# A change to a kernel

A Trainium2 kernel in Tile for eight cores. Each change is traced through the code before it is run; then its result is given, and at the end why.

## The inputs

From the reference program:

~~~python
D_MODEL = 1024
BATCH = 1
SEQ = 256
DEPTH = 2
HEAD_DIM = 64
H_A = 4
H_B = 4
H_C = 8
D_MIX = (H_A + H_B + H_C) * HEAD_DIM
IDX_HEADS = 8
IDX_DIM = 64
TOPK_MAX = 256
DILATIONS = ((128, 1), (512, 4), (2048, 16))
Q_BLOCK = 128
D_FF = 2816
N_MOD = 9
IN_COLS = 3 * D_MIX + IDX_HEADS * IDX_DIM + IDX_DIM + IDX_HEADS
EPS = 1e-6
kernel_name = 'hybrid_dsa_stickbreak_dilated_macaron_adaln'
_drawn_inputs = setup_float32
def setup_float32(seed: int = 0) -> dict:
    key = jax.random.key(0)
    ks = jax.random.split(key, 24)
    f32 = jnp.float32
    L, D = DEPTH, D_MODEL
    def nrm(k, shape, scale):
        return jax.random.normal(k, shape, f32) * scale
    def gain(k, shape):
        return 1.0 + 0.05 * jax.random.normal(k, shape, f32)
    return {
        'x': nrm(ks[0], (BATCH, SEQ, D), 1.0),
        'c': nrm(ks[1], (BATCH, D), 1.0),
        'w_ada': nrm(ks[2], (L, D, N_MOD * D), 0.5 * D ** -0.5),
        'b_ada': nrm(ks[3], (L, N_MOD * D), 0.02),
        'norm_ffn1': gain(ks[4], (L, D)),
        'w_gate1': nrm(ks[5], (L, D, D_FF), D ** -0.5),
        'w_up1': nrm(ks[6], (L, D, D_FF), D ** -0.5),
        'w_down1': nrm(ks[7], (L, D_FF, D), D_FF ** -0.5),
        'norm_mix': gain(ks[8], (L, D)),
        'w_in': nrm(ks[9], (L, D, IN_COLS), D ** -0.5),
        'qn_a': gain(ks[10], (L, HEAD_DIM)),
        'kn_a': gain(ks[11], (L, HEAD_DIM)),
        'qn_c': gain(ks[12], (L, HEAD_DIM)),
        'kn_c': gain(ks[13], (L, HEAD_DIM)),
        'g_out': gain(ks[14], (L, D_MIX)),
        'w_out': nrm(ks[15], (L, D_MIX, D), D_MIX ** -0.5),
        'norm_ffn2': gain(ks[16], (L, D)),
        'w_gate2': nrm(ks[17], (L, D, D_FF), D ** -0.5),
        'w_up2': nrm(ks[18], (L, D, D_FF), D ** -0.5),
        'w_down2': nrm(ks[19], (L, D_FF, D), D_FF ** -0.5),
    }
def setup_float32(seed=0):
    import zlib
    import numpy as np
    out = dict(_drawn_inputs(seed))
    spreads = {}
    factors = {'norm_ffn1': 3.479,
     'qn_a': 6.543,
     'kn_a': 7.548,
     'qn_c': 5.5,
     'kn_c': 6.939,
     'norm_ffn2': 4.286}
    for name, (base, spread) in spreads.items():
        noise = np.random.default_rng([zlib.crc32(name.encode()), seed]).standard_normal(out[name].shape)
        drawn = base * np.exp(spread * noise) if base else spread * noise
        out[name] = jnp.asarray(drawn.astype(out[name].dtype))
    for name, factor in factors.items():
        out[name] = (out[name] * factor).astype(out[name].dtype)
    return out
def setup_inputs():
    return {k: jnp.asarray(v).astype(jnp.bfloat16) for k, v in setup_float32(0).items()}
~~~

## The kernel

This version passes the check below. Parts that the changes do not touch are left out, as marked.

~~~python
import contextlib
import numpy as np
import concourse.bass as bass
from concourse import mybir
BF = mybir.dt.bfloat16
H16 = mybir.dt.float16
F32 = mybir.dt.float32
I32 = mybir.dt.int32
ALU = mybir.AluOpType
ACT = mybir.ActivationFunctionType
AX = mybir.AxisListType
# ... lines 12 to 17 stand in the diff
    return {
        "x": (None, None, CORES),
# ... lines 20 to 32 left out
def _consts():
# ... lines 34 to 53 left out
    bc = np.zeros((8, 128, 384), np.float32)
# ... lines 55 to 77 left out
def _body(tc, ins, out):
    nc = tc.nc
    pid = nc.partition_id()
    hf = pid % 2
    hd = pid // 2
    cn = {k: nc.inline_tensor(v, name="c_" + k) for k, v in _consts().items()}
    with contextlib.ExitStack() as es:
        pool = es.enter_context(tc.sbuf_pool(name="sb", bufs=1))
        rot = es.enter_context(tc.sbuf_pool(name="rot", bufs=1))
        ps = es.enter_context(tc.psum_pool(name="ps", bufs=1))
        def mm_tile(shape, dt=F32, name="mm"):
            return ps.tile(shape, dt, name=name, tag="mm", bufs=6)
        def sm_tile(shape, dt=F32, name="sm"):
            return ps.tile(shape, dt, name=name, tag="sm", bufs=2)
        def tmp(shape, dt, name, bufs=1):
# ... lines 93 to 184 stand in the diff
        blk = load_const("blk", [128, 2], cn["blk"][:, :], F32)
        hmask = load_const("hmask", [128, 2], cn["hmask"][bass.ds(pid, 1)].rearrange("o p f -> (o p) f"), F32)
        idxmask = load_const("idxmask", [128, 256], cn["idxmask"][bass.ds(hf, 1)].rearrange("o p f -> (o p) f"), F32)
# ... lines 188 to 194 stand in the diff
        nc.vector.memset(phalf[:], -0.5)
        gsc = pool.tile([128, 3], F32, name="gsc")
        nc.vector.memset(gsc[:], 0.5)
# ... lines 198 to 218 stand in the diff
                inc = cc.remote_dma_broadcast_einops(dst, src, remote_sem=recv, **kw)
                cc.wait_inc(recv, inc, acquire=[dst])
        def gather(dst, src, stream):
# ... lines 222 to 224 left out
        md = {l: pool.tile([128, 9], F32, name=f"md{l}") for l in range(2)}
        gain = {l: pool.tile([128, 3], F32, name=f"gain{l}") for l in range(2)}
        gates = {l: pool.tile([128, 3], F32, name=f"gate{l}") for l in range(2)}
        def mods_send(l, ms, name):
            nm = len(ms)
            p = sm_tile([128, nm, 8], name="pm" + name)
            for i, m in enumerate(ms):
                for b in range(8):
                    mm(p[:, i, b:b + 1], lhsT=ada[l][:, m * 1024 + b * 128:m * 1024 + b * 128 + 128], rhs=cond[:], start=True, stop=True)
            ms_ = pool.tile([128, 8, nm], F32, name="ms" + name)
            nc.scalar.copy(ms_[:], p[:].rearrange("p m b -> p b m"))
            mr = pool.tile([128, 8, nm], F32, name="mr" + name)
            a2a(mr[:], ms_[:], "M")
            return mr
        def mods_recv(l, mr, nm, name, spans):
            red = pool.tile([128, nm], F32, name="red" + name)
            nc.vector.tensor_reduce(out=red[:], in_=mr[:].rearrange("p r m -> p m r"), axis=AX.X, op=ALU.add)
            o = 0
            for a, b in spans:
                nc.vector.tensor_add(md[l][:, a:b], red[:, o:o + b - a], colt[:, l * 9 + a:l * 9 + b])
                o += b - a
# ... lines 246 to 254 stand in the diff
            nc.tensor.transpose(xp[:, h * 128:(h + 1) * 128], x0[:, h, :], identb[:])
        for h in range(2):
            nc.vector.tensor_copy(xT[h][:], xp[:, h * 128:(h + 1) * 128])
        PW = 132
        def x_first(l, s, h):
            pay = tmp([128, PW], H16, "pay", 4)
            sq = tmp([128, 128], F32, "sq", 2)
            nc.scalar.activation(sq[:], xT[h][:], ACT.Square)
            nc.vector.tensor_scalar(out=pay[:, 0:128], in0=xT[h][:], scalar1=gain[l][:, s:s + 1], scalar2=None, op0=ALU.mult)
            if s == 0:
                nc.vector.tensor_copy(pay[:, 128:130], md[l][:, 0:4:3])
            else:
                nc.vector.tensor_copy(pay[:, 128:130], md[l][:, 3 * s:3 * s + 1].to_broadcast([128, 2]))
            return pay, sq
        def x_send(ctx, h, rcv):
            pay, sq = ctx
            st = sm_tile([128, 1], name="st")
            mm(st[:], lhsT=sq[:], rhs=cst[:], start=True, stop=True)
            nc.vector.tensor_scalar(out=pay[:, 130:132].bitcast(F32), in0=st[:], scalar1=EPS / 8, scalar2=None, op0=ALU.add)
            gather(rcv[:, h].bitcast(I32), pay[:].bitcast(I32), "AB"[h])
        def new_rcv(l, s):
# ... lines 276 to 282 stand in the diff
            rb = [None, None]
            def r_first(h):
                ms = tmp([128, 1], F32, "msf", 2)
                nc.vector.tensor_reduce(out=ms[:], in_=rcv[:, h, :, 130:132].bitcast(F32).rearrange("p k c -> p c k"), axis=AX.X, op=ALU.add)
# ... lines 287 to 292 stand in the diff
                first = None
                for q, w in enumerate((wg, wu)):
                    for j in range(8):
                        x = mm(p[0:n, q, :], lhsT=w[:, j, o:o + n], rhs=rcv[:, h, j, 0:129], start=(j == 0), stop=(j == 7))
                        first = first or x
                if rc is not None:
                    rp = sm_tile([128, 128], name="rp")
                    mm(rp[:], lhsT=rc[:].to_broadcast([128, 128]), rhs=identf[:], start=True, stop=True)
                    rb[h] = tmp([128, 128], F32, "rbf", 2)
                    nc.scalar.copy(rb[h][:], rp[:])
# ... lines 303 to 315 stand in the diff
                    for r in range(8):
                        mm(p[r // 4][:, r % 4, :], lhsT=d[0:n, b, r * 128:(r + 1) * 128], rhs=hid[h][0:n, b, :],
# ... lines 318 to 324 left out
            def finish(h, rs):
# ... lines 326 to 336 left out
                nl, ns, nr = nxt
                box = []
                def a():
# ... lines 340 to 343 left out
                    box.append(x_first(nl, ns, h))
                def b():
# ... lines 346 to 364 stand in the diff
                post()
            fA[0]()
            fB = finish(1, down(1))
            fA[1]()
            return fB
# ... lines 370 to 391 stand in the diff
                ms[h] = tmp([128, 1], F32, "ms", 2)
                nc.vector.tensor_reduce(out=ms[h][:], in_=rm[:, h, :, 130:132].bitcast(F32).rearrange("p k c -> p c k"), axis=AX.X, op=ALU.add)
                rc[h] = tmp([128, 1], F32, "rc", 2)
# ... lines 395 to 399 left out
            def spread(h):
                rp = sm_tile([128, 256], name="rp2")
                mm(rp[0:1, 128:256], lhsT=rinv[h][:], rhs=identf[:], start=True, stop=False, skip_group_check=True)
                mm(rp[:, 0:128], lhsT=rc[h][:].to_broadcast([128, 128]), rhs=identf[:], start=True, stop=True, skip_group_check=True)
                nc.scalar.copy(rrow[:, hs[h]], rp[0:1, 128:256])
                nc.scalar.copy(rbq[:, hs[h]], rp[:, 0:128])
# ... lines 406 to 413 stand in the diff
            def proj_v(h):
                for j in range(8):
                    mm(pv[:, h, :], lhsT=rm[:, h, j, 0:128], rhs=th[:, j, 256:448], start=(h == 0 and j == 0), stop=False, skip_group_check=True)
            def rank1(dst, lhsT, rhs):
                mm(dst, lhsT=lhsT, rhs=rhs, start=False, stop=True, skip_group_check=True)
            KK = tmp([128, 256], H16, "KK")
            ki2 = tmp([128, 256], H16, "ki2")
            Q1 = tmp([128, 256], H16, "Q1")
            K1 = tmp([128, 256], H16, "K1")
            V = tmp([128, 2, 192], H16, "V")
            def evac_kk(h):
                nc.vector.tensor_mul(KK[:, hs[h]], pkk[:, hs[h]], rbq[:, hs[h]])
# ... lines 426 to 434 stand in the diff
                nv = tmp([128, 4], F32, "nv", 2)
                nc.vector.tensor_scalar(out=nv[:], in0=pn[:], scalar1=1.0 / 64, scalar2=e2[h][:], op0=ALU.mult, op1=ALU.add)
                nr = tmp([128, 4], F32, "nr", 2)
                nc.gpsimd.tensor_tensor(out=nr[:], in0=nv[:], in1=phalf[:, 0:4], op=ALU.pow)
                return nr
            def norm2(h, nr):
                nk2 = tmp([128, 4, 64], F32, "nk2", 2)
                nc.scalar.copy(nk2[:], nr[:].unsqueeze(2).to_broadcast([128, 4, 64]))
                pnb = sm_tile([128, 2, 128], name="pnb")
                for q in range(2):
                    mm(pnb[:, q, :], lhsT=nk2[:, 2 * q:2 * q + 2, :].rearrange("p a b -> p (a b)"), rhs=identf[:], start=True, stop=True)
                nb = tmp([128, 2, 128], F32, "nb", 2)
# ... lines 447 to 460 stand in the diff
            pv = mm_tile([128, 2, 192], name="pv")
            proj_v(0)
            rank1(pkk[:, hs[0]], br[:, 512:640], rrow[:, hs[0]])
            for q in range(2):
# ... lines 465 to 507 stand in the diff
                for g in range(2):
                    for q in range(2):
                        ksrc = (ki2 if q == 0 else KK)[64 * q:64 * q + 64, :]
# ... lines 511 to 521 stand in the diff
                    m8 = tmp([128, 8], F32, "m8", 2)
                    nc.vector.max(out=m8[:], in_=wk[:])
                    yield m8
# ... lines 525 to 530 left out
            def step(n):
                r = None
# ... lines 533 to 582 stand in the diff
            pc = tmp([128, 384], H16, "pc")
            dg = tmp([128, 3, 128], H16, "dg")
            QB = ((0, 128), (128, 256))
# ... lines 586 to 605 stand in the diff
            nc.vector.tensor_tensor_reduce(out=la2[:], in0=pa[:], in1=mb[:], scale=-1.0, scalar=3.0e38, op0=ALU.add, op1=ALU.min, accum_out=mx[:, 2:3])
            pct = mm_tile([128, 3, 128], name="pct")
# ... lines 608 to 619 stand in the diff
            nc.scalar.activation(pac[:], la2[:], ACT.Exp, bias=mx[:, 2:3], scale=-1.0, accum_out=lsum[:, 2:3])
            nc.vector.reciprocal(rls[:, 2:3], lsum[:, 2:3])
            nc.vector.tensor_scalar(out=dg[:, 2, :], in0=ident16[:], scalar1=rls[:, 2:3], scalar2=None, op0=ALU.mult)
# ... lines 623 to 628 left out
            for b in range(2):
                mm(pocq[:, 1, :], lhsT=ptc[:, 1 + b, :], rhs=V[:, b, 128:192], start=(b == 0), stop=(b == 1))
# ... lines 631 to 638 stand in the diff
            for h in range(2):
                nc.scalar.activation(sqo[:], pocq[:, h, :], ACT.Square, scale=512.0 ** -0.5, accum_out=sto[:, h:h + 1])
# ... lines 641 to 661 left out
            ro = tmp([128, 6], F32, "ro")
            warm(4)
            pyc = mm_tile([128, 2, 128], name="pyc")
            pyb = mm_tile([128, 2, 128], name="pyb")
            for h in range(2):
                for k in range(8):
                    mm(pyc[:, h, :], lhsT=oc[0:64, k, hs[h]], rhs=wo[l][0:64, k, :], start=(k == 0), stop=(k == 7))
                    if k % 2 == 0:
                        mm(pyb[:, h, :], lhsT=oc[64:128, k + h, 0:128], rhs=wo[l][64:128, 4 + k // 2, :], start=(k == 0), stop=(k == 6))
            nc.vector.tensor_reduce(out=so[:, 0:4], in_=oc[:, :, 256:264].bitcast(F32).rearrange("p k c -> p c k"), axis=AX.X, op=ALU.add)
# ... lines 672 to 687 stand in the diff
                for g in range(2):
                    mm(pyt[h][:], lhsT=y3[h][:, g, :], rhs=ident16[:], start=(g == 0), stop=False)
# ... lines 690 to 699 stand in the diff
        rcv = new_rcv(0, 0)
        ctx = [x_first(0, 0, h) for h in range(2)]
        for h in range(2):
            x_send(ctx[h], h, rcv)
        warm(5)
        fin = pool.tile([128, 2, 8, 128], BF, name="fin")
# ... lines 706 to 756 stand in the diff
~~~

## The check

Each version is built for the chip and then run in the instruction-level simulator with its race detector on. The run must end, and the outputs must be finite and agree with the reference within bounds. A version can fail by a data race, a semaphore race, a deadlock, NaN or inf, wrong values, a read of memory that it has not written, or a refusal by the build. The simulator fills memory that was never written with NaN and refuses most reads of bytes that still belong to an earlier tile. Tile gives a tile its slot at its first write; tiles of one tag take their slots in the order in which the code first writes them, while other ready work may be reordered; a deadlock over slots is found when the kernel is built.

## Change 1, to the kernel above

~~~diff
--- before.py
+++ after.py
@@ -12,6 +12,7 @@
 GROUPS = [list(range(8))]
 CORES = ("core_a", "core_b", "hbm")
 NEG = -1.0e30
+DEPTH = 4
 EPS = 1e-6
 MB = [(0, 128), (128, 128), (256, 96)]
 def input_shard_spec():
@@ -93,92 +94,99 @@
             return rot.tile(shape, dt, name=name, tag=name, bufs=bufs)
         def mm(*a, **k):
             return nc.tensor.matmul(*a, **k)
-        paced = []
         SYNC = mybir.DependencyInfo(mybir.DependencyClass.Sync, mybir.DependencyReason.DATA)
-        def gate(after):
-            paced.append(after)
-        def dma(dst, src, depth=2):
+        chain = []
+        todo = []
+        def start(dst, src, after=None):
             i = nc.sync.dma_start(out=dst, in_=src)
-            if depth and len(paced) >= depth:
-                tc.add_manual_dep(i.ins, paced[-depth].ins.name, SYNC, reason="pace")
-            if depth:
-                paced.append(i)
-            return i
+            if after is not None:
+                tc.add_manual_dep(i.ins, after.ins.name, SYNC, reason="gate")
+            if len(chain) >= DEPTH:
+                tc.add_manual_dep(i.ins, chain[-DEPTH].ins.name, SYNC, reason="pace")
+            chain.append(i)
+        def dma(dst, src):
+            todo.append((dst, src))
+        def issue(n=None, after=None):
+            n = len(todo) if n is None else n
+            for dst, src in todo[:n]:
+                start(dst, src, after)
+            del todo[:n]
         rows = pool.tile([64, 128], BF, name="rows")
         nc.vector.memset(rows[:], 0.0)
         ada = {0: pool.tile([128, 9216], BF, name="ada0", tag="ada"), 1: None}
-        def load_ada(l, m0, m1, depth=2):
-            dma(ada[l][:, m0 * 1024:m1 * 1024], ins["w_ada"][l][:, m0 * 1024:m1 * 1024], depth)
+        def load_ada(l, m0, m1):
+            dma(ada[l][:, m0 * 1024:m1 * 1024], ins["w_ada"][l][:, m0 * 1024:m1 * 1024])
         def load_const(name, shape, src, dt):
             t = pool.tile(shape, dt, name=name)
             dma(t[:], src)
             return t
-        nc.scalar.dma_start(out=rows[24:25, :], in_=ins["c"][:, :])
-        load_ada(0, 0, 2, 3)
+        crow = pool.tile([1, 128], BF, name="crow")
+        nc.scalar.dma_start(out=crow[:], in_=ins["c"][:, :])
+        load_ada(0, 0, 1)
+        load_ada(0, 1, 2)
+        load_ada(0, 3, 4)
+        x0 = pool.tile([128, 2, 128], BF, name="x0")
+        dma(x0[:], ins["x"][0].rearrange("(h p) f -> p h f", p=128))
+        issue()
+        scr = pool.tile([128, 1], F32, name="scr")
+        scr2 = pool.tile([128, 1], F32, name="scr2")
+        nc.vector.memset(scr[:], 0.0)
+        one = pool.tile([1, 1], BF, name="one")
+        nc.vector.memset(one[:], 1.0)
+        def table(fn):
+            nc.scalar.activation(scr2[:], scr[:], fn)
+        table(ACT.Silu)
         identf = pool.tile([128, 128], F32, name="identf")
         nc.scalar.dma_start(out=identf[:], in_=cn["identf"][:, :])
-        load_ada(0, 3, 4, 3)
         for i, n in enumerate(("norm_ffn1", "norm_mix", "norm_ffn2")):
             nc.scalar.dma_start(out=rows[18 + 2 * i:20 + 2 * i, :], in_=ins[n][:, :])
-        x0 = pool.tile([128, 2, 128], BF, name="x0")
-        dma(x0[:], ins["x"][0].rearrange("(h p) f -> p h f", p=128), 3)
         bada = ins["b_ada"].rearrange("l (m c) -> (l m) c", c=1024)
-        dma(rows[0:18, :], bada[:, bass.ds(pid * 128, 128)], 0)
+        nc.scalar.dma_start(out=rows[0:18, :], in_=bada[:, bass.ds(pid * 128, 128)])
         ident16 = pool.tile([128, 128], H16, name="ident16")
         identb = pool.tile([128, 128], BF, name="identb")
         nc.vector.tensor_copy(identb[:], identf[:])
         nc.vector.tensor_copy(ident16[:], identf[:])
-        def load_gu(l, i, depth=2):
+        def load_gu(l, i):
             r = []
             for n, nm in (("wg", "w_gate"), ("wu", "w_up")):
                 t = pool.tile([128, 8, 352], BF, name=f"{n}{l}{i}", tag=n, bufs=3)
                 s = ins[f"{nm}{i}"][l].rearrange("(j p) f -> p j f", p=128)
                 for a in range(2):
-                    dma(t[:, 4 * a:4 * a + 4], s[:, 4 * a:4 * a + 4], depth)
+                    dma(t[:, 4 * a:4 * a + 4], s[:, 4 * a:4 * a + 4])
                 r.append(t)
             return r
-        def load_down(l, i, depth=2):
+        def load_down(l, i):
             d = pool.tile([128, 3, 1024], BF, name=f"wd{l}{i}", tag="wd", bufs=3)
             for b in range(2):
-                dma(d[:, b, :], ins[f"w_down{i}"][l][b * 128:b * 128 + 128, :], depth)
-            dma(d[0:96, 2, :], ins[f"w_down{i}"][l][256:352, :], depth)
+                dma(d[:, b, :], ins[f"w_down{i}"][l][b * 128:b * 128 + 128, :])
+            dma(d[0:96, 2, :], ins[f"w_down{i}"][l][256:352, :])
             return d
         def alloc_in(l):
             return (pool.tile([128, 8, 648], BF, name=f"wi{l}"), pool.tile([128, 8, 512], BF, name=f"wh{l}"))
-        def load_in(l, part, depth=2):
+        def load_in(l, part):
             w = ins["w_in"][l]
             ti, th = win[l]
             if part == 0:
                 s = w[:, 768:1352].rearrange("(j p) f -> p j f", p=128)
                 for a in range(4):
-                    dma(ti[:, 2 * a:2 * a + 2, 0:512], s[:, 2 * a:2 * a + 2, 0:512], depth)
-                dma(ti[:, :, 576:648], s[:, :, 512:584], depth)
-                dma(ti[:, :, 512:576], w[:, bass.ds(hd * 64 + 1608, 64)].rearrange("(j p) f -> p j f", p=128), depth)
+                    dma(ti[:, 2 * a:2 * a + 2, 0:512], s[:, 2 * a:2 * a + 2, 0:512])
+                dma(ti[:, :, 576:648], s[:, :, 512:584])
+                dma(ti[:, :, 512:576], w[:, bass.ds(hd * 64 + 1608, 64)].rearrange("(j p) f -> p j f", p=128))
             else:
                 for dst, off, idx in ((0, 0, hd), (64, 2120, pid), (128, 256, hd), (192, 2632, pid),
                                       (256, 512, hd), (320, 1864, hd), (384, 3144, pid), (448, 1352, hd)):
-                    dma(th[:, :, dst:dst + 64], w[:, bass.ds(idx * 64 + off, 64)].rearrange("(j p) f -> p j f", p=128), depth)
-        def load_out(l, depth=2):
+                    dma(th[:, :, dst:dst + 64], w[:, bass.ds(idx * 64 + off, 64)].rearrange("(j p) f -> p j f", p=128))
+        def load_out(l):
             t = pool.tile([128, 12, 128], BF, name=f"wo{l}")
-            dma(t[0:64, 0:8], ins["w_out"][l][512:1024, :].rearrange("(k p) f -> p k f", p=64), depth)
-            dma(t[64:128, 0:8], ins["w_out"][l][0:512, :].rearrange("(k p) f -> p k f", p=64), depth)
-            dma(t[0:64, 8:12], ins["w_out"][l][0:256, :].rearrange("(k p) f -> p k f", p=64), depth)
+            dma(t[0:64, 0:8], ins["w_out"][l][512:1024, :].rearrange("(k p) f -> p k f", p=64))
+            dma(t[64:128, 0:8], ins["w_out"][l][0:512, :].rearrange("(k p) f -> p k f", p=64))
+            dma(t[0:64, 8:12], ins["w_out"][l][0:256, :].rearrange("(k p) f -> p k f", p=64))
             return t
         gu, wd, win, wo = {}, {}, {}, {}
         gu[0, 1] = load_gu(0, 1)
         wd[0, 1] = load_down(0, 1)
         load_ada(0, 2, 3)
-        load_ada(0, 4, 6)
-        load_ada(0, 6, 8)
-        load_ada(0, 8, 9)
-        for l in range(2):
-            for dst, off, idx in ((0, 512, pid), (64, 256, hd)):
-                dma(rows[32 + l:33 + l, dst:dst + 64], ins["g_out"][l:l + 1, bass.ds(idx * 64 + off, 64)], 0)
-            for dst in (0, 64):
-                dma(rows[34 + l:35 + l, dst:dst + 64], ins["g_out"][l:l + 1, bass.ds(hd * 64, 64)], 0)
-        for i, n in enumerate(("qn_a", "qn_c", "kn_a", "kn_c")):
-            c0 = 64 * (i % 2)
-            dma(rows[36 + 2 * (i // 2):38 + 2 * (i // 2), c0:c0 + 64], ins[n][:, :], 0)
+        load_ada(0, 4, 5)
         win[0] = alloc_in(0)
         load_in(0, 0)
         load_in(0, 1)
@@ -188,7 +196,7 @@
         biasc = load_const("biasc", [128, 2, 384], cn["biasc"][bass.ds(pid, 1)].rearrange("o p s f -> (o p) s f"), H16)
         biasa = load_const("biasa", [128, 2, 256], cn["biasa"][bass.ds(pid, 1)].rearrange("o p s f -> (o p) s f"), H16)
         maskb = load_const("maskb", [128, 256], cn["maskb"][bass.ds(hf, 1)].rearrange("o p f -> (o p) f"), H16)
-        wo[0] = load_out(0)
+        issue()
         cst = pool.tile([128, 1], F32, name="cst")
         nc.vector.memset(cst[:], 1.0 / 1024)
         phalf = pool.tile([128, 8], F32, name="phalf")
@@ -198,21 +206,14 @@
         nc.vector.memset(gsc[:, 1:2], 1.0)
         wz = pool.tile([128, 512], H16, name="wz")
         nc.vector.memset(wz[:], 0.0)
-        scr = pool.tile([128, 1], F32, name="scr")
-        scr2 = pool.tile([128, 1], F32, name="scr2")
-        nc.vector.memset(scr[:], 0.0)
-        def table(fn):
-            nc.scalar.activation(scr2[:], scr[:], fn)
         def warm(n):
             t = mm_tile([128, 512], name="warm")
             for i in range(n):
                 mm(t[:], lhsT=ident16[:], rhs=wz[:], start=True, stop=True)
-        rt = sm_tile([128, 32], BF, name="rt")
-        nc.tensor.transpose(rt[:], rows[0:32, :], identb[0:32, 0:32])
-        colt = pool.tile([128, 32], F32, name="colt")
-        nc.vector.tensor_copy(colt[:], rt[:])
+        pc_ = sm_tile([128, 1], name="pcond")
+        mm(pc_[:], lhsT=crow[:], rhs=one[:], start=True, stop=True)
         cond = pool.tile([128, 1], H16, name="cond")
-        nc.scalar.activation(cond[:], colt[:, 24:25], ACT.Silu)
+        nc.scalar.activation(cond[:], pc_[:], ACT.Silu)
         def exchange(dst, src, stream, **kw):
             with tc.collective(replica_groups=GROUPS, shared_outs=[dst], sems=1, stream=stream) as cc:
                 (recv,) = cc.sems
@@ -246,9 +247,13 @@
         def gain_cols(l, s0, s1):
             nc.vector.scalar_tensor_tensor(out=gain[l][:, s0:s1], in0=md[l][:, 3 * s0 + 1:3 * s1 - 1:3], scalar=1.0,
                                            in1=colt[:, 18 + 2 * s0 + l:17 + 2 * s1 + l:2], op0=ALU.add, op1=ALU.mult)
-        def gate_cols(l):
-            nc.vector.tensor_mul(gates[l][:], md[l][:, 2:9:3], gsc[:])
+        def gate_cols(l, s0, s1):
+            nc.vector.tensor_mul(gates[l][:, s0:s1], md[l][:, 3 * s0 + 2:3 * s1:3], gsc[:, s0:s1])
         mra = mods_send(0, [0, 1, 3], "a")
+        rt = sm_tile([128, 32], BF, name="rt")
+        nc.tensor.transpose(rt[:], rows[0:32, :], identb[0:32, 0:32])
+        colt = pool.tile([128, 32], F32, name="colt")
+        nc.vector.tensor_copy(colt[:], rt[:])
         xT = [pool.tile([128, 128], F32, name=f"xT{h}") for h in range(2)]
         xp = sm_tile([128, 256], BF, name="xp")
         for h in range(2):
@@ -276,7 +281,7 @@
             return pool.tile([128, 2, 8, PW], H16, name=f"rcv{l}{s}", tag=f"rcv{s}")
         def residual(p, l, s, h):
             nc.vector.scalar_tensor_tensor(out=xT[h][:], in0=p, scalar=gates[l][:, s:s + 1], in1=xT[h][:], op0=ALU.mult, op1=ALU.add)
-        def ffn(l, i, s, rcv, nxt, prev, hook=None):
+        def ffn(l, i, s, rcv, nxt, prev, loads=(0, 0), hook=None):
             wg, wu = gu[l, i]
             d = wd[l, i]
             hid = [tmp([128, 3, 128], H16, "hid", 2) for _ in range(2)]
@@ -287,6 +292,7 @@
                 rc = tmp([128, 1], F32, "rcf", 2)
                 nc.gpsimd.tensor_tensor(out=rc[:], in0=ms[:], in1=phalf[:, 0:1], op=ALU.pow)
                 return rc
+            pend = []
             def block(h, b, rc=None):
                 o, n = MB[b]
                 p = mm_tile([128, 2, 129], name="pgu")
@@ -303,13 +309,21 @@
                 bc = tmp([128, 2], F32, "bcol", 3)
                 nc.vector.tensor_copy(bc[0:n, :], p[0:n, :, 128])
                 t1 = tmp([128, 2, 128], F32, "t1", 3)
-                nc.vector.tensor_mul(t1[0:n], p[0:n, :, 0:128], rb[h][0:n, :].unsqueeze(1).to_broadcast([n, 2, 128]))
+                nc.vector.tensor_mul(t1[0:n, 0, :], p[0:n, 0, 0:128], rb[h][0:n, :])
                 sg = tmp([128, 128], F32, "sg", 3)
                 nc.scalar.activation(sg[0:n, :], t1[0:n, 0, :], ACT.Silu, bias=bc[0:n, 0:1])
-                nc.vector.scalar_tensor_tensor(out=hid[h][0:n, b, :], in0=t1[0:n, 1, :], scalar=bc[0:n, 1:2],
-                                               in1=sg[0:n, :], op0=ALU.add, op1=ALU.mult)
+                nc.vector.tensor_mul(t1[0:n, 1, :], p[0:n, 1, 0:128], rb[h][0:n, :])
+                flush()
+                def fin_():
+                    nc.vector.scalar_tensor_tensor(out=hid[h][0:n, b, :], in0=t1[0:n, 1, :], scalar=bc[0:n, 1:2],
+                                                   in1=sg[0:n, :], op0=ALU.add, op1=ALU.mult)
+                pend.append(fin_)
                 return first
+            def flush():
+                if pend:
+                    pend.pop()()
             def down(h):
+                flush()
                 snd = tmp([128, 8, 128], H16, "snd", 2)
                 p = [mm_tile([128, 4, 128], name="pd") for _ in range(2)]
                 for b, (o, n) in enumerate(MB):
@@ -346,19 +360,18 @@
                     x_send(box[0], h, nr)
                 return a, b
             rc = r_first(0)
-            first = block(0, 0, rc)
+            issue(loads[0], block(0, 0, rc))
             block(0, 1)
             prev[0]()
             block(0, 2)
             prev[1]()
-            gate(first)
             if nxt is None:
                 dgate = tmp([128, 128], H16, "dgate")
                 nc.vector.tensor_scalar(out=dgate[:], in0=ident16[:], scalar1=gates[l][:, s:s + 1], scalar2=None, op0=ALU.mult)
             fA = finish(0, down(0))
+            rc = r_first(1)
+            issue(loads[1], block(1, 0, rc))
             post = hook() if hook else None
-            rc = r_first(1)
-            block(1, 0, rc)
             block(1, 1)
             block(1, 2)
             if post:
@@ -370,22 +383,19 @@
         brow = {}
         def bias_row(l, rcv, part):
             ti, th = win[l]
-            if part == 0:
-                brow[l] = pool.tile([1, 1160], H16, name=f"brow{l}", tag="brow")
             w, o, n, d0 = ((ti, 0, 512, 0), (ti, 512, 136, 512), (th, 0, 512, 648))[part]
             p = mm_tile([1, 512], name="pb")
             for j in range(8):
                 mm(p[:, 0:n], lhsT=rcv[:, 0, j, 129:130], rhs=w[:, j, o:o + n], start=(j == 0), stop=(j == 7))
             nc.scalar.copy(brow[l][:, d0:d0 + n], p[:, 0:n])
-        def mix(l, rcv, rm, nxt, prev):
+        def mix(l, rcv, rm, nxt, prev, loads, hook):
             ti, th = win[l]
             ms, rc, rinv, e2, rb = ([None, None] for _ in range(5))
             rrow = tmp([1, 256], H16, "rrow")
             rbq = tmp([128, 256], F32, "rbq")
             rrow_q = rrow[:, bass.ds(hf * 128, 128)]
             hs = (slice(0, 128), slice(128, 256))
-            bias_row(l, rcv, 0)
-            br = brow[l]
+            br = brow[l] = pool.tile([1, 1160], H16, name=f"brow{l}", tag="brow")
             def own(j):
                 return rm[:, bass.ds(hf, 1), j, 0:128].rearrange("p o t -> p (o t)")
             def stats(h):
@@ -406,8 +416,8 @@
             def proj_kk(h):
                 for j in range(8):
                     mm(pkk[:, hs[h]], lhsT=ti[:, j, 512:640], rhs=rm[:, h, j, 0:128], start=(h == 0 and j == 0), stop=False, skip_group_check=True)
-            def proj_qk(h):
-                for q in range(2):
+            def proj_qk(h, qs=(0, 1)):
+                for q in qs:
                     for j in range(8):
                         mm(pqk[:, q, hs[h]], lhsT=th[:, j, q * 128:q * 128 + 128], rhs=rm[:, h, j, 0:128],
                            start=(h == 0 and q == 0 and j == 0), stop=False, skip_group_check=True)
@@ -426,9 +436,11 @@
                 nc.vector.tensor_mul(ki2[0:64, hs[h]], pkk[64:128, hs[h]], rbq[64:128, hs[h]])
             def evac_v(h):
                 nc.scalar.mul(V[:, h, :], pv[:, h, :], rc[h][:])
-            def norm1(h):
+            def norm0(h):
                 sqk = tmp([128, 2, 128], F32, "sqk", 2)
                 nc.scalar.activation(sqk[:], pqk[:, :, hs[h]], ACT.Square)
+                return sqk
+            def norm1(h, sqk):
                 pn = sm_tile([128, 4], name="pn")
                 for q in range(2):
                     mm(pn[:, 2 * q:2 * q + 2], lhsT=sqk[:, q, :], rhs=blk[:], start=True, stop=True)
@@ -447,14 +459,15 @@
                 nc.scalar.mul(nb[:, 0, :], pnb[:, 0, :], gam[:, l:l + 1])
                 nc.scalar.copy(nb[:, 1, :], pnb[:, 1, :])
                 return nb
+            table(ACT.Exp)
+            bias_row(l, rcv, 0)
+            bias_row(l, rcv, 2)
             prev[0]()
             bias_row(l, rcv, 1)
             pkk = mm_tile([128, 256], name="pkk")
             proj_kk(0)
             stats(0)
             prev[1]()
-            bias_row(l, rcv, 2)
-            table(ACT.Exp)
             pqk = mm_tile([128, 2, 256], name="pqk")
             proj_qk(0)
             spread(0)
@@ -465,43 +478,43 @@
                 rank1(pqk[:, q, hs[0]], br[:, 648 + q * 128:776 + q * 128], rrow[:, hs[0]])
             rank1(pv[:, 0, :], rrow[:, hs[0]], br[:, 904:1096])
             evac_kk(0)
-            nrA = norm1(0)
             evac_v(0)
-            nbA = norm2(0, nrA)
-            nc.vector.tensor_mul(Q1[:, hs[0]], pqk[:, 0, hs[0]], nbA[:, 0, :])
-            nc.vector.tensor_mul(K1[:, hs[0]], pqk[:, 1, hs[0]], nbA[:, 1, :])
+            sqA = norm0(0)
             for j in range(8):
                 x = mm(pkk[:, hs[1]], lhsT=ti[:, j, 512:640], rhs=rm[:, 1, j, 0:128], start=False, stop=False, skip_group_check=True)
                 if j == 0:
-                    gate(x)
+                    issue(loads, x)
             stats(1)
             pqi = mm_tile([128, 4, 128], name="pqi")
             def proj_qi(b):
                 for j in range(8):
                     mm(pqi[:, b, :], lhsT=ti[:, j, b * 128:b * 128 + 128], rhs=own(j), start=(b == 0 and j == 0), stop=False, skip_group_check=True)
+            nrA = norm1(0, sqA)
             proj_qi(0)
-            proj_qi(1)
             spread(1)
             pwi = sm_tile([128, 8], name="pwi")
             for j in range(8):
                 mm(pwi[:], lhsT=own(j), rhs=ti[:, j, 640:648], start=(j == 0), stop=False)
-            proj_qi(2)
+            proj_qi(1)
             mm(pwi[:], lhsT=rrow_q, rhs=br[:, 640:648], start=False, stop=True)
             rank1(pkk[:, hs[1]], br[:, 512:640], rrow[:, hs[1]])
             rank1(pqi[:, 0, :], br[:, 0:128], rrow_q)
             rank1(pqi[:, 1, :], br[:, 128:256], rrow_q)
+            proj_qi(2)
             proj_qi(3)
             rank1(pqi[:, 2, :], br[:, 256:384], rrow_q)
             rank1(pqi[:, 3, :], br[:, 384:512], rrow_q)
-            evac_kk(1)
             wsel = tmp([128, 8], F32, "wsel")
             nc.vector.tensor_copy(wsel[:], pwi[:])
+            wdg = tmp([128, 8, 128], H16, "wdg")
+            for h in (5, 7):
+                nc.gpsimd.tensor_scalar(out=wdg[:, h, :], in0=ident16[:], scalar1=wsel[:, h:h + 1], scalar2=None, op0=ALU.mult)
+            evac_kk(1)
             qi = tmp([128, 4, 128], H16, "qi")
             nc.scalar.copy(qi[:, 0:2], pqi[:, 0:2])
+            for h in (0, 2, 1, 3, 4, 6):
+                nc.vector.tensor_scalar(out=wdg[:, h, :], in0=ident16[:], scalar1=wsel[:, h:h + 1], scalar2=None, op0=ALU.mult)
             nc.scalar.copy(qi[:, 2:4], pqi[:, 2:4])
-            wdg = tmp([128, 8, 128], H16, "wdg")
-            for h in range(8):
-                nc.vector.tensor_scalar(out=wdg[:, h, :], in0=ident16[:], scalar1=wsel[:, h:h + 1], scalar2=None, op0=ALU.mult)
             rl = tmp([128, 8, 256], H16, "rl")
             for gp in range(2):
                 pr = [mm_tile([128, 2, 256], name="pr") for _ in range(2)]
@@ -511,11 +524,20 @@
                         mm(pr[q][:, g, :], lhsT=qi[64 * q:64 * q + 64, 2 * gp + g, :], rhs=ksrc, start=True, stop=True)
                 nc.vector.tensor_scalar(out=rl[:, 4 * gp:4 * gp + 3:2, :], in0=pr[0][:], scalar1=0.0, scalar2=None, op0=ALU.max)
                 nc.scalar.activation(rl[:, 4 * gp + 1:4 * gp + 4:2, :], pr[1][:], ACT.Relu)
+            pqb = sm_tile([128, 128], name="pqb")
+            for j in range(8):
+                mm(pqb[0:64, :], lhsT=th[:, j, 448:512], rhs=own(j), start=(j == 0), stop=False)
+            mm(pqb[0:64, :], lhsT=br[:, 1096:1160], rhs=rrow_q, start=False, stop=True)
+            proj_qk(1, (0,))
             psc = mm_tile([128, 256], name="psc")
             for i, h in enumerate((0, 2, 1, 3, 4, 6, 5, 7)):
                 mm(psc[:], lhsT=wdg[:, h, :], rhs=rl[:, h, :], start=(i == 0), stop=(i == 7))
             S = tmp([128, 256], F32, "S")
             nc.vector.tensor_add(S[:], psc[:], idxmask[:])
+            qbr = tmp([128, 128], F32, "qbr")
+            nc.scalar.copy(qbr[0:64, :], pqb[0:64, :])
+            qb = tmp([128, 128], H16, "qb")
+            nc.gpsimd.tensor_tensor(out=qb[0:64, :], in0=qbr[0:64, :], in1=rbq[0:64, bass.ds(hf * 128, 128)], op=ALU.mult)
             def topk():
                 wk = S
                 for it in range(8):
@@ -533,50 +555,66 @@
                 for _ in range(n):
                     r = next(tk)
                 return r
-            proj_qk(1)
+            proj_qk(1, (1,))
             for q in range(2):
                 rank1(pqk[:, q, hs[1]], br[:, 648 + q * 128:776 + q * 128], rrow[:, hs[1]])
+            sqB = norm0(1)
+            pz = mm_tile([128, 256], name="pz")
+            mm(pz[:], lhsT=ident16[:], rhs=maskb[:], start=True, stop=False)
+            mm(pz[:], lhsT=qb[0:64, :], rhs=KK[0:64, ::-1], start=False, stop=True)
+            tz = tmp([128, 256], F32, "tz")
+            nc.scalar.activation(tz[:], pz[:], ACT.Tanh, scale=1.0 / 16)
+            uu = tmp([128, 256], F32, "uu")
+            nc.gpsimd.tensor_scalar(out=uu[:], in0=tz[:], scalar1=-0.5, scalar2=0.5, op0=ALU.mult, op1=ALU.add)
             step(3)
-            nrB = norm1(1)
+            nrB = norm1(1, sqB)
+            proj_v(1)
+            rank1(pv[:, 1, :], rrow[:, hs[1]], br[:, 904:1096])
+            nbA = norm2(0, nrA)
             raw = tmp([128, 2, 128], F32, "raw")
             nc.scalar.copy(raw[:], pqk[:, :, hs[1]])
-            pqb = sm_tile([128, 128], name="pqb")
-            for j in range(8):
-                mm(pqb[0:64, :], lhsT=th[:, j, 448:512], rhs=own(j), start=(j == 0), stop=False)
-            mm(pqb[0:64, :], lhsT=br[:, 1096:1160], rhs=rrow_q, start=False, stop=True)
-            qbr = tmp([128, 128], F32, "qbr")
-            nc.scalar.copy(qbr[0:64, :], pqb[0:64, :])
-            qb = tmp([128, 128], H16, "qb")
-            nc.gpsimd.tensor_tensor(out=qb[0:64, :], in0=qbr[0:64, :], in1=rbq[0:64, bass.ds(hf * 128, 128)], op=ALU.mult)
-            proj_v(1)
-            rank1(pv[:, 1, :], rrow[:, hs[1]], br[:, 904:1096])
+            step(1)
+            pp = tmp([128, 257], F32, "pp")
+            nc.gpsimd.memset(pp[:, 0:1], 1.0)
+            nc.vector.tensor_tensor_scan(out=pp[:, 1:257], data0=uu[:], data1=uu[:], initial=1.0, op0=ALU.mult, op1=ALU.bypass)
+            ab = tmp([128, 256], H16, "ab")
+            nc.gpsimd.tensor_tensor(out=ab[:, ::-1], in0=pp[:, 0:256], in1=pp[:, 1:257], op=ALU.subtract)
+            step(1)
+            nc.vector.tensor_mul(Q1[:, hs[0]], pqk[:, 0, hs[0]], nbA[:, 0, :])
+            step(1)
+            nc.vector.tensor_mul(K1[:, hs[0]], pqk[:, 1, hs[0]], nbA[:, 1, :])
             evac_v(1)
-            pz = mm_tile([128, 256], name="pz")
-            mm(pz[:], lhsT=ident16[:], rhs=maskb[:], start=True, stop=False)
             pl = mm_tile([128, 384], name="pl")
             for i in range(2):
                 mm(pl[:], lhsT=ident16[:], rhs=biasc[:, i, :], start=(i == 0), stop=False, skip_group_check=True)
             pa = mm_tile([128, 256], name="pa")
             for i in range(2):
                 mm(pa[:], lhsT=ident16[:], rhs=biasa[:, i, :], start=(i == 0), stop=False, skip_group_check=True)
-            mm(pz[:], lhsT=qb[0:64, :], rhs=KK[0:64, ::-1], start=False, stop=True)
-            tz = tmp([128, 256], F32, "tz")
-            nc.scalar.activation(tz[:], pz[:], ACT.Tanh, scale=1.0 / 16)
             nbB = norm2(1, nrB)
-            uu = tmp([128, 256], F32, "uu")
-            nc.gpsimd.tensor_scalar(out=uu[:], in0=tz[:], scalar1=-0.5, scalar2=0.5, op0=ALU.mult, op1=ALU.add)
             nc.gpsimd.tensor_tensor(out=K1[:, hs[1]], in0=raw[:, 1, :], in1=nbB[:, 1, :], op=ALU.mult)
             nc.gpsimd.tensor_tensor(out=Q1[:, hs[1]], in0=raw[:, 0, :], in1=nbB[:, 0, :], op=ALU.mult)
-            step(6)
-            pp = tmp([128, 257], F32, "pp")
-            nc.gpsimd.memset(pp[:, 0:1], 1.0)
-            nc.vector.tensor_tensor_scan(out=pp[:, 1:257], data0=uu[:], data1=uu[:], initial=1.0, op0=ALU.mult, op1=ALU.bypass)
-            ab = tmp([128, 256], H16, "ab")
-            nc.gpsimd.tensor_tensor(out=ab[:, ::-1], in0=pp[:, 0:256], in1=pp[:, 1:257], op=ALU.subtract)
+            pay = tmp([128, 264], H16, "payo")
+            nc.gpsimd.memset(pay[64:128, 128:256], 0.0)
+            sqo = tmp([128, 64], F32, "sqo", 2)
+            sto = tmp([128, 4], F32, "sto")
+            pbt = mm_tile([128, 2, 128], H16, name="pbt")
+            for b in range(2):
+                nc.tensor.transpose(pbt[:, b, :], ab[:, b * 128:(b + 1) * 128], ident16[:])
+            ptb = tmp([128, 2, 128], H16, "ptb")
+            nc.scalar.copy(ptb[:], pbt[:])
+            pob = mm_tile([128, 192], name="pob")
+            for b in range(2):
+                mm(pob[64:128, 0:128], lhsT=V[:, b, 64:128], rhs=ptb[:, b, :], start=(b == 0), stop=(b == 1))
+            pobq = sm_tile([128, 64], name="pobq")
+            for b in range(2):
+                mm(pobq[:], lhsT=ptb[:, b, :], rhs=V[:, b, 64:128], start=(b == 0), stop=(b == 1))
+            nc.scalar.mul(pay[64:128, 0:128], pob[64:128, 0:128], gcol[64:128, l:l + 1])
+            nc.scalar.activation(sqo[:], pobq[:], ACT.Square, scale=1.0 / 16, accum_out=sto[:, 2:3])
             mm(pl[:, 0:128], lhsT=Q1[64:128, 0:128], rhs=K1[64:128, 0:128], start=False, stop=True, skip_group_check=True)
             mm(pl[:, 128:384], lhsT=Q1[64:128, 128:256], rhs=K1[64:128, :], start=False, stop=True, skip_group_check=True)
             mm(pa[:], lhsT=Q1[0:64, bass.ds(hf * 128, 128)], rhs=K1[0:64, :], start=False, stop=True, skip_group_check=True)
-            step(3)
+            step(4)
+            post = hook() if hook else None
             mx = tmp([128, 3], F32, "mx")
             lsum = tmp([128, 3], F32, "lsum")
             rls = tmp([128, 3], F32, "rls")
@@ -586,20 +624,11 @@
             for q, (o, n) in enumerate(QB):
                 nc.vector.tensor_reduce(out=mx[:, q:q + 1], in_=pl[:, o:o + n], axis=AX.X, op=ALU.max, negate=True)
                 nc.scalar.activation(pc[:, o:o + n], pl[:, o:o + n], ACT.Exp, bias=mx[:, q:q + 1], accum_out=lsum[:, q:q + 1])
-            pay = tmp([128, 264], H16, "payo")
-            nc.gpsimd.memset(pay[64:128, 128:256], 0.0)
-            sqo = tmp([128, 64], F32, "sqo", 2)
-            sto = tmp([128, 4], F32, "sto")
-            pbt = mm_tile([128, 2, 128], H16, name="pbt")
-            for b in range(2):
-                nc.tensor.transpose(pbt[:, b, :], ab[:, b * 128:(b + 1) * 128], ident16[:])
-            ptb = tmp([128, 2, 128], H16, "ptb")
-            nc.scalar.copy(ptb[:], pbt[:])
-            step(2)
+            step(3)
             nc.vector.reciprocal(rls[:, 0:2], lsum[:, 0:2])
             for q in range(2):
                 nc.vector.tensor_scalar(out=dg[:, q, :], in0=ident16[:], scalar1=rls[:, q:q + 1], scalar2=None, op0=ALU.mult)
-            m8 = step(1)
+            m8 = step(2)
             mb = tmp([128, 256], F32, "mb")
             nc.vector.tensor_scalar(out=mb[:], in0=S[:], scalar1=m8[:, 7:8], scalar2=NEG, op0=ALU.is_lt, op1=ALU.mult)
             la2 = tmp([128, 256], F32, "la2")
@@ -608,12 +637,6 @@
             mm(pct[:, 0, :], lhsT=pc[:, 0:128], rhs=dg[:, 0, :], start=True, stop=True)
             for b in range(2):
                 mm(pct[:, 1 + b, :], lhsT=pc[:, 128 + b * 128:256 + b * 128], rhs=dg[:, 1, :], start=True, stop=True)
-            pob = mm_tile([128, 192], name="pob")
-            for b in range(2):
-                mm(pob[64:128, 0:128], lhsT=V[:, b, 64:128], rhs=ptb[:, b, :], start=(b == 0), stop=(b == 1))
-            pobq = sm_tile([128, 64], name="pobq")
-            for b in range(2):
-                mm(pobq[:], lhsT=ptb[:, b, :], rhs=V[:, b, 64:128], start=(b == 0), stop=(b == 1))
             ptc = tmp([128, 3, 128], H16, "ptc")
             nc.scalar.copy(ptc[:], pct[:])
             pac = tmp([128, 256], H16, "pac")
@@ -631,8 +654,6 @@
             pat = mm_tile([128, 2, 128], name="pat")
             for b in range(2):
                 mm(pat[:, b, :], lhsT=pac[:, b * 128:(b + 1) * 128], rhs=dg[:, 2, :], start=True, stop=True)
-            nc.scalar.mul(pay[64:128, 0:128], pob[64:128, 0:128], gcol[64:128, l:l + 1])
-            nc.scalar.activation(sqo[:], pobq[:], ACT.Square, scale=1.0 / 16, accum_out=sto[:, 2:3])
             pta = tmp([128, 2, 128], H16, "pta")
             nc.vector.tensor_copy(pta[:], pat[:])
             nc.scalar.mul(pay[0:64, 0:256], poc[:], gcol[0:64, l:l + 1])
@@ -672,16 +693,19 @@
             nc.gpsimd.tensor_tensor(out=ro[:, 0:4], in0=so[:, 0:4], in1=phalf[:, 0:4], op=ALU.pow)
             y3 = [tmp([128, 3, 128], H16, "y3", 2) for _ in range(2)]
             pyt = [mm_tile([128, 128], name="pyt") for _ in range(2)]
-            pya = [[mm_tile([128, 2, 128], name="pya") for _ in range(2)]][0]
+            pya = [mm_tile([128, 2, 128], name="pya") for _ in range(2)]
+            for h in range(2):
+                nc.scalar.mul(y3[h][:, 0, :], pyc[:, h, :], ro[:, h:h + 1])
+                nc.vector.tensor_scalar(out=y3[h][:, 1, :], in0=pyb[:, h, :], scalar1=ro[:, 2 + h:3 + h], scalar2=None, op0=ALU.mult)
+            if post:
+                post()
+            warm(2)
             for kk in range(4):
                 for t in range(2):
                     w = wo[l][0:64, 8 + kk, :] if t == 0 else wo[l][64:128, kk, :]
                     for h in range(2):
                         mm(pya[t][64 * t:64 * t + 64, h, :], lhsT=od[64 * t:64 * t + 64, 2 * kk + h, 0:64], rhs=w,
                            start=(kk == 0 and h == 0), stop=(kk == 3), skip_group_check=True)
-            for h in range(2):
-                nc.scalar.mul(y3[h][:, 0, :], pyc[:, h, :], ro[:, h:h + 1])
-                nc.vector.tensor_scalar(out=y3[h][:, 1, :], in0=pyb[:, h, :], scalar1=ro[:, 2 + h:3 + h], scalar2=None, op0=ALU.mult)
             nc.vector.tensor_reduce(out=so[:, 4:6], in_=od[:, :, 64:68].bitcast(F32).rearrange("p k c -> p c k"), axis=AX.X, op=ALU.add)
             nc.gpsimd.tensor_tensor(out=ro[:, 4:6], in0=so[:, 4:6], in1=phalf[:, 0:2], op=ALU.pow)
             for h in range(2):
@@ -690,10 +714,13 @@
             for h in range(2):
                 nc.vector.tensor_scalar(out=y3[h][0:64, 2, :], in0=pya[0][0:64, h, :], scalar1=ro[0:64, 4 + h:5 + h], scalar2=None, op0=ALU.mult)
                 nc.scalar.mul(y3[h][64:128, 2, :], pya[1][64:128, h, :], ro[64:128, 4 + h:5 + h])
+            ctx = []
+            for h in range(2):
                 mm(pyt[h][:], lhsT=y3[h][:, 2, :], rhs=ident16[:], start=False, stop=True)
                 residual(pyt[h][:], l, 1, h)
-                nl, ns, nr_ = nxt
-                x_send(x_first(nl, ns, h), h, nr_)
+                ctx.append(x_first(nxt[0], nxt[1], h))
+            for h in range(2):
+                x_send(ctx[h], h, nxt[2])
             warm(3)
         mods_recv(0, mra, 3, "a", ((0, 2), (3, 4)))
         gain_cols(0, 0, 1)
@@ -706,51 +733,67 @@
         nop = (lambda: None, lambda: None)
         gcol = pool.tile([128, 4], F32, name="gcol")
         gam = pool.tile([128, 2], F32, name="gam")
+        for dst, off, idx in ((0, 512, pid), (64, 256, hd)):
+            nc.scalar.dma_start(out=rows[32:34, dst:dst + 64], in_=ins["g_out"][:, bass.ds(idx * 64 + off, 64)])
+        for dst in (0, 64):
+            nc.scalar.dma_start(out=rows[34:36, dst:dst + 64], in_=ins["g_out"][:, bass.ds(hd * 64, 64)])
+        for i, n in enumerate(("qn_a", "qn_c", "kn_a", "kn_c")):
+            c0 = 64 * (i % 2)
+            nc.scalar.dma_start(out=rows[36 + 2 * (i // 2):38 + 2 * (i // 2), c0:c0 + 64], in_=ins[n][:, :])
         def hook0():
-            mrb = mods_send(0, [2, 4, 5, 6, 7, 8], "b")
+            mrb = mods_send(0, [2, 4], "b")
             rt2 = sm_tile([128, 32], BF, name="rt2")
             nc.tensor.transpose(rt2[:], rows[32:64, :], identb[32:64, 32:64])
             def post():
-                mods_recv(0, mrb, 6, "b", ((2, 3), (4, 9)))
-                gain_cols(0, 1, 3)
-                gate_cols(0)
                 nc.vector.tensor_copy(gcol[:], rt2[:, 0:4])
                 colt2 = tmp([128, 4], F32, "colt2")
                 nc.vector.tensor_copy(colt2[:], rt2[:, 4:8])
                 nc.vector.scalar_tensor_tensor(out=gam[:], in0=colt2[:, 0:2], scalar=0.125, in1=colt2[:, 2:4], op0=ALU.mult, op1=ALU.mult)
+                mods_recv(0, mrb, 2, "b", ((2, 3), (4, 5)))
+                gain_cols(0, 1, 2)
+                gate_cols(0, 0, 1)
+            return post
+        def hook0b():
+            mrd = mods_send(0, [5, 6, 7, 8], "d")
+            def post():
+                mods_recv(0, mrd, 4, "d", ((5, 9),))
+                gain_cols(0, 2, 3)
+                gate_cols(0, 1, 3)
             return post
         def hook1():
             mrc = mods_send(1, list(range(9)), "c")
             def post():
                 mods_recv(1, mrc, 9, "c", ((0, 9),))
                 gain_cols(1, 0, 3)
-                gate_cols(1)
+                gate_cols(1, 0, 3)
             return post
         end = nop
         for l in range(2):
             rm = new_rcv(l, 1)
-            end = ffn(l, 1, 0, rcv, (l, 1, rm), end, hook0 if l == 0 else None)
-            if l == 1:
-                load_in(1, 1)
-                wo[1] = load_out(1)
-            rcv2 = new_rcv(l, 2)
-            mix(l, rcv, rm, (l, 2, rcv2), end)
+            end = ffn(l, 1, 0, rcv, (l, 1, rm), end, (0, 0) if l == 0 else (5, 8), hook0 if l == 0 else None)
             if l == 0:
-                gu[0, 2] = load_gu(0, 2, 3)
-                wd[0, 2] = load_down(0, 2, 3)
+                load_ada(0, 5, 7)
+                load_ada(0, 7, 9)
+                wo[0] = load_out(0)
+                gu[0, 2] = load_gu(0, 2)
+                wd[0, 2] = load_down(0, 2)
                 ada[1] = pool.tile([128, 9216], BF, name="ada1", tag="ada")
                 for m in range(0, 9, 2):
-                    load_ada(1, m, min(m + 2, 9), 3)
+                    load_ada(1, m, min(m + 2, 9))
             else:
-                gu[1, 2] = load_gu(1, 2, 3)
-                wd[1, 2] = load_down(1, 2, 3)
+                gu[1, 2] = load_gu(1, 2)
+                wd[1, 2] = load_down(1, 2)
+            rcv2 = new_rcv(l, 2)
+            mix(l, rcv, rm, (l, 2, rcv2), end, None, hook0b if l == 0 else None)
             if l == 0:
                 rcv = new_rcv(1, 0)
-                end = ffn(0, 2, 2, rcv2, (1, 0, rcv), nop, hook1)
                 gu[1, 1] = load_gu(1, 1)
                 wd[1, 1] = load_down(1, 1)
                 win[1] = alloc_in(1)
                 load_in(1, 0)
+                load_in(1, 1)
+                wo[1] = load_out(1)
+                end = ffn(0, 2, 2, rcv2, (1, 0, rcv), nop, (4, 4), hook1)
             else:
                 end = ffn(1, 2, 2, rcv2, None, nop)
                 end[0]()
~~~

### Trace

1. Hunks in order.
 - `DEPTH = 4`; the queue `todo`, with `start`/`issue`, replaces `gate` and per-call depths.
 - `crow`, `one` and `table` are new or move up. Small row loads go to the scalar queue. `load_ada(0, 5..)` and `wo[0]` leave the prologue.
 - `cond` now comes from a K=1 matmul into `pcond` (tag sm). `rt`/`colt` follow `mods_send(0, [0, 1, 3], "a")`.
 - `gate_cols` takes a range.
 - `ffn` takes `loads` and delays the `hid` write through `pend`; the hook moves after `block(1, 0, rc)`.
 - `mix` reorders projections, norms, the B branch, steps and output; it calls a hook.
 - The end splits hook0 into "b" and "d", moves row DMAs, and queues weights, with `ada1` on the one-slot tag "ada".

2. Is every queued load issued before its first read? The first `issue()` covers ada blocks 0, 1, 3 and `x0`; "a" reads exactly `[0, 1, 3]`. The second covers gu01, wd01, ada 2 and 4, win[0] and the constants; hook0 reads `[2, 4]`. `ffn(0,1)` has loads (0, 0), and `n = len(todo) if n is None else n` keeps 0 as 0. After it the list holds ada 5–6 and 7–8, wo0 (3), gu02 (4), wd02 (3), ada1 (5), all issued by `issue(loads, x)` with None. hook0b reads `[5, 6, 7, 8]` later in that mix.

3. Layer 1 by count: gu11 4, wd11 3, `load_in(1, 0)` 4+2=6, `load_in(1, 1)` 8, wo1 3, total 24. `ffn(0, 2, ..., (4, 4))` issues gu11, then wd11 plus one piece of wi1. `ffn(1, 1)` with (5, 8) issues the remaining 5 of part 0 and all 8 of part 1. Three wo1 loads remain; gu12 and wd12 join them, and mix(1) issues all ten. `bias_row(1)` finds win[1] complete, and `ffn(1, 2)` finds its weights issued. No load is stranded.

4. Can pacing form a cycle? DMA i waits on `chain[-DEPTH]`, four loads earlier, and on `after`, a matmul already traced. The gating matmul in ffn reads gu of its own stage, issued earlier. In mix it reads `ti` and `rm`, neither in the batch it gates. All edges point backward. Fourth users of wg, wu, wd (gu12, wd12) need gu01/wd01, last read in ffn(0,1).

5. The ada slot is the serious question. ada1's first write is traced at `issue(loads, x)`, while `mods_send(0, [5, 6, 7, 8], "d")` still reads ada0 later in the code, and the tag has one slot. Does this deadlock? ada0's release depends on all its accessors, so ada1's DMAs wait for the "d" matmuls. Those matmuls need the ada 5–8 loads, first in the batch, and `cond`. Neither comes behind ada1: the five ada1 loads are last in the batch, and wo0, gu02 and wd02 precede them. The next paced loads, gu11 in ffn(0,2), come after hook0b. The "d" matmuls are ready work that may be scheduled while ada1 waits. `ada[0]` keeps its own handle, so "d" does not read ada1. The wait resolves with no edge back.

6. Row data: `mm(pc_[:], lhsT=crow[:], rhs=one[:], ...)` has K=1, M=128, N=1, both bf16, f32 in PSUM; `crow` comes by DMA and `one` by memset. The product by 1.0 is c itself. Row 24 is now zero, and no printed reader uses colt column 24. The g_out and qn/kn rows fill 32–39 before `rows[32:64, :]` is transposed in hook0; the remaining rows are zero from the memset. `colt` is written before `mods_recv(0, mra, ...)`.

7. Modulation columns. "b" writes md 2 and 4. `gain_cols(0, 1, 2)` reads md 4:5:3 and colt 20:21:2, one column each; `gate_cols(0, 0, 1)` reads md 2:3:3. The following `x_first(0, 1)` wants gain 1 and md 3, from "a". "d" writes 5–8; `gain_cols(0, 2, 3)` reads md 7 and colt 22; `gate_cols(0, 1, 3)` reads md 5 and 8. `post()` in mix precedes `residual(pyt[h][:], l, 1, h)` and `x_first(0, 2)`. Every gate has a writer ahead of its reader.

8. Does `pend` lose a block? block(0,0) appends; block(0,1) pops it, then appends; block(0,2) likewise; `down(0)` flushes the third before reading `hid[0]`. The same happens for h=1. Each closure captures its own call's `bc`, `t1`, `sg`; those tags have three slots and at most two are pending.

9. PSUM tag mm, six slots. pkk, pqk, pv, pqi plus two `pr` make six. The second `pr` pair needs releases: gp0's pair frees after its relu, pkk after `evac_kk(1)`, pqi after the `qi` copies; none waits on the second pair. psc is read by S. Through pz, pqk and pv are still live; pl's first write follows `evac_v(1)` and the pqk reads. Then pl, pa, pbt, pob fit. At the end the writes run pyc, pyb, warm, pya ×2, pyt ×2: seven, but pyc and pyb are read into `y3` before `warm(2)` and the warm tile has no reader. No slot cycle.

10. Tag sm, two slots: pn, rp2 and pwi are each drained by vector or scalar before the tile two later depends on them; then pqb, pn, pnb, pnb, pobq, pm"d". In hook0, `rt2` is held until `post()`, yet only block(1,1) and block(1,2) intervene, with `rc=None`, so no sm is taken; pm"b" drains into `ms_`.

11. pqk accumulation: only h=0, q=0, j=0 has start; `proj_qk(1, (0,))` and `(1,)` write fresh hs[1] columns, whose bits are clear after that start, so they overwrite then add. The delayed reads of hs[0] see finished columns, as the later writes go to hs[1]. Shared-bank access between engines is serialized by Tile.

12. New orders in mix: `qb` needs rbq from both spreads, done. `pz` needs both halves of KK, done by `evac_kk(1)`. `pob` needs V from `evac_v(1)`, done. nr, nk2 and nb have two slots for A and B. The gpsimd `wdg` writes for 5 and 7 take SBUF operands only. Steps: 3+1+1+1+4+3+2=15, as formerly 3+6+3+2+1=15, so `m8` is the same maximum.

13. The exchange "d" receives into its own tile `mrd`, and all cores run it in the same position. How the streams are ordered is left open. SBUF growth is a few hundred bytes; the total cannot be formed.

14. No fault is found. The riskiest access is ada1's load over ada0 before "d" reads it in code order; it is closed by the release depending on every accessor and by the ada1 loads standing last in `todo`. The forecast is a pass, with a slot deadlock as the main residual risk.

Verdict before the run: it passes the check (chance of passing: 80 in 100).

### Result

The version passed the check.

## Why change 1 passed

A near version deadlocked:

~~~text
concourse.bass_interp.DeadlockException: Deadlock detected!
Tile pp_2218 (needed by I-2219, InstMemset from kernel.py::581) is waiting for a slot of tag 'pp' (without tag= or offset=, a tile's tag is its name) of pool 'rot' (bufs=1); all of that tag's slots are held by pp_936.
Tile payo_2246 (needed by I-2247, InstMemset from kernel.py::600) is waiting for a slot of tag 'payo' (without tag= or offset=, a tile's tag is its name) of pool 'rot' (bufs=1); all of that tag's slots are held by payo_964.
Tile brow0_614 (needed by I-624, InstTensorCopy from kernel.py::392) is waiting for a slot of tag 'brow' of pool 'sb' (bufs=1); all of that tag's slots are held by brow0_597.
[cut]
~~~

From that version to this one:

~~~diff
--- before.py
+++ after.py
@@ -384,6 +384,4 @@
         def bias_row(l, rcv, part):
             ti, th = win[l]
-            if part == 0:
-                brow[l] = pool.tile([1, 1160], H16, name=f"brow{l}", tag="brow")
             w, o, n, d0 = ((ti, 0, 512, 0), (ti, 512, 136, 512), (th, 0, 512, 648))[part]
             p = mm_tile([1, 512], name="pb")
@@ -398,6 +396,5 @@
             rrow_q = rrow[:, bass.ds(hf * 128, 128)]
             hs = (slice(0, 128), slice(128, 256))
-            bias_row(l, rcv, 0)
-            br = brow[l]
+            br = brow[l] = pool.tile([1, 1160], H16, name=f"brow{l}", tag="brow")
             def own(j):
                 return rm[:, bass.ds(hf, 1), j, 0:128].rearrange("p o t -> p (o t)")
~~~

The order could most easily break at `brow`, a tag with one slot. `mix` now calls `bias_row` for parts 0, 2 and 1. All three calls and every `rank1` must use one tile. The line that keeps this is `br = brow[l] = pool.tile([1, 1160], H16, name=f"brow{l}", tag="brow")`, run once per `mix`, while `bias_row` only writes `brow[l]`.

In the near version `bias_row` made a tile whenever `part == 0`. An early `bias_row(l, rcv, 0)` was followed by `br = brow[l]`. The later part 0 call printed after `table(ACT.Exp)` lies outside the two differing hunks, so it ran as well. It made a second tile, while `br` still named the first.

The message says so: `brow0_614`, needed by an InstTensorCopy, waits for the slot held by `brow0_597`. The first tile is released only after its later `rank1` readers.

The rest of the cycle is likely as follows. The copies into the second tile cannot run, so three `pb` tiles keep their banks. The later ACT work, the writes of `sq` and `rrow` among it, stays behind these copies in the kernel's `manual_schedule` order, so PE does not get to the `rank1` readers of `br`. The `pp` and `payo` lines are likely later layer 1 tiles held up behind this.

The deciding rule, that a slot is freed only after all accessors of its tile, comes from Tile; the message shows that the slot was still held.

On a chip. No chip run of this version is shown, and a pass in the simulator leaves that open.

The trace in hindsight. The forecast was right. Steps 4, 5, 9 and 10 carried it, by tracing slots and load order. Recounted, the 24 queued loads, the split 4, 4, 5 and 8, the last ten loads and both step sums of 15 hold.

The gap is `brow`: no step names its moved allocation, although step 1 goes through the hunks in order. Step 3 mentions `bias_row(1)` only for its weights. The pass therefore rests partly on an unexamined place, the very one that broke in the near version.

Step 13 left the streams open and formed no space total. The pass settles the `ada1` slot doubt of step 5 for the build, and the doubts about slot cycles in steps 9 and 10.

To carry over. When a helper that allocates a one-slot tile is called again or moved, check that the allocation runs once per use, and that every alias such as `br` names the tile which the later calls write.
